# A change to a kernel

A Trainium2 kernel in Tile. Each change is traced through the code before it is run; then its result is given, and at the end why.

## The inputs

From the reference program:

~~~python
D_MODEL = 1024
BATCH = 1
SEQ = 512
DEPTH = 1
EPS = 1e-5
SSD_EXPAND = 2
D_SSD = SSD_EXPAND * D_MODEL
SSD_HEAD_DIM = 64
SSD_HEADS = D_SSD // SSD_HEAD_DIM
SSD_GROUPS = 4
SSD_STATE = 128
SSD_CONV = 4
SSD_CHUNK = 128
D_CONV_IN = D_SSD + 2 * SSD_GROUPS * SSD_STATE
POOL_WINDOWS = (2, 4, 8, 16)
N_POOL_GROUPS = len(POOL_WINDOWS)
D_POOL = D_MODEL
POOL_GROUP_DIM = D_POOL // N_POOL_GROUPS
N_BRANCHES = 2
IN_SPLITS = (D_SSD, D_CONV_IN, SSD_HEADS, D_POOL, N_BRANCHES * D_MODEL)
D_IN_PROJ = sum(IN_SPLITS)
N_EXPERTS = 32
TOP_K = 4
D_EXPERT = D_MODEL
SWIGLU_LIMIT = 7.0
SWIGLU_ALPHA = 1.702
MOE_BLOCK = 128
kernel_name = 'hybrid_ssd_pool_moe_adaln_block'
_first_inputs = setup_inputs
~~~

## The kernel

This version passes the check below. Parts that the changes do not touch are left out, as marked.

~~~python
from contextlib import ExitStack
import numpy as np
import concourse.bass as bass
import concourse.tile as tile
from concourse import mybir
from concourse._compat import with_exitstack
F32 = mybir.dt.float32
F32R = mybir.dt.float32r
BF16 = mybir.dt.bfloat16
I32 = mybir.dt.int32
U32 = mybir.dt.uint32
AF = mybir.ActivationFunctionType
ALU = mybir.AluOpType
AX = mybir.AxisListType
PSUM = bass.MemoryType.PSUM
DRAM = bass.MemoryType.DRAM
P = 128
D = 1024
T = 512
NB = 4
KD = 8
NH = 32
NE = 32
EPS = 1e-5
LIM = 7.0
ALPHA = 1.702
C_ID, C_TRI, C_IOTA, C_RC, C_P, C_P5, C_B, C_PM, C_NP = 0, 128, 256, 385, 449, 450, 451, 455, 457
C_KR, C_KC, C_BD, C_CAP, C_H = 458, 490, 491, 495, 527
C_N = 528
C_STRI, C_E = 528, 656
C_ALL = 688
Q_CW, Q_CB, Q_SN, Q_PS, Q_NM, Q_C, Q_NF, Q_DS = 0, 96, 120, 136, 144, 152, 160, 168
Q_N = 184
R_AL, R_DB, R_BR = 0, 32, 64
R_N = 96
FIXED, SMALL = 1, 15
def room(r):
    return 192 if r == NE - 1 else 64 if FIXED <= r < FIXED + SMALL else P
def order_of_ranks():
    s, f = iter(range(FIXED, FIXED + SMALL)), iter(range(FIXED + SMALL, NE - 1))
    kinds = [s, s] + [f, s] * 5 + [None, s] + [f, s] * 5 + [f] * 5 + [s, s]
    return list(range(FIXED)) + [next(k) if k else NE - 1 for k in kinds]
@with_exitstack
def hybrid_block(ctx: ExitStack, tc: tile.TileContext, cst, cols, rows, xt, xf, wad0, wada, bada,
# ... lines 45 to 47 left out
    V, S, G, TE, SP = nc.vector, nc.scalar, nc.gpsimd, nc.tensor, nc.sync
    sb = ctx.enter_context(tc.tile_pool(name="sb", bufs=1))
    pm = ctx.enter_context(tc.tile_pool(name="pm", bufs=4, space=PSUM))
    dr = ctx.enter_context(tc.tile_pool(name="dr", bufs=1, space=DRAM))
    uid = [0]
    def T_(tag, cols_, dt=F32, parts=P):
        uid[0] += 1
        return sb.tile([parts, cols_], dt, tag=tag, name=f"{tag}_{uid[0]}")
    def bank(tag="mm"):
        uid[0] += 1
        return pm.tile([P, 512], F32, tag=tag, name=f"{tag}_{uid[0]}")
    class Halves:
        def __init__(self, tag):
            self.t, self.i = T_(tag, 1024), -1
        def __call__(self):
            self.i += 1
            o = self.i % 2 * 512
            return self.t[:, o:o + 512]
    class Rot:
        def __init__(self, tags):
            self.tags, self.i = tags, -1
        def __call__(self, cols_=512, dt=F32, parts=P):
            self.i += 1
            return T_(self.tags[self.i % len(self.tags)], cols_, dt, parts)
    def stt(out_, in0, s, in1, op0, op1):
        V.scalar_tensor_tensor(out_, in0, s, in1, op0, op1)
    def tt(out_, in0, in1, op):
        V.tensor_tensor(out_, in0, in1, op=op)
    def split(hi, lo, src):
        S.activation(hi, src, AF.Copy)
        V.tensor_tensor(lo, src, hi.bitcast(F32), op=ALU.subtract)
# ... lines 79 to 104 left out
    def load(src, tag=None, n=2048):
        r = T_(tag, n) if tag else raw(n)
        SP.dma_start(r, src)
        return r
    wh_rot, wl_rot = Rot(["wh0", "wh1"]), Rot(["wl0", "wl1"])
    def load_split(src, m=2048, r=None):
        r = r or load(src, n=m)
        hi, lo = wh_rot(m, F32R), wl_rot(m, F32R)
        for i in range(0, m, 1024):
            split(hi[:, i:i + 1024], lo[:, i:i + 1024], r[:, i:i + 1024])
        return hi, lo
# ... lines 116 to 124 left out
    ada_w.append([load(wad0[1, i], t) for i, t in enumerate(("r3", "r4"))])
    us.append(load(wu[1]))
    ada_w[1] += [load(wad0[1, i + 2], t) for i, t in enumerate(("S4", "S5"))]
    def xk(k):
        return xT[k // 4][:, (k % 4) * 512:(k % 4 + 1) * 512]
# ... lines 130 to 133 left out
    E = T_("E", 32, F32R)
# ... lines 135 to 140 left out
    y_d = dr.tile([T + P, D], F32, name="y_d")
    def ada_bias(ps, groups):
        for j, g in enumerate(groups):
            TE.matmul(ps[j * 32:(j + 1) * 32, :], E[0:64, g:g + 1].bitcast(F32).to_broadcast([64, 32]), b12.bitcast(F32),
                      start=True, stop=False)
    def rows_to_cols(row, n=4):
        pc = bank("ss")
        for i in range(4):
            TE.transpose(pc[:, i * 32 * n:(i + 1) * 32 * n], row[0:32 * n, i * P:(i + 1) * P], ident[0:32 * n, 0:32 * n])
        return pc[:, 0:P * n].rearrange("p (i j x) -> p j i x", i=4, j=n)[:, :, :, 0]
    def by4(t):
        return t.rearrange("p (j i) -> p j i", i=4)
# ... lines 153 to 161 left out
    S.activation(rstd, ssq, AF.Sqrt, bias=eps1, scale=1.0 / D)
# ... lines 163 to 167 left out
    def hh(k):
        return hhT[k // 4][:, (k % 4) * 512:(k % 4 + 1) * 512]
    def hl(k):
        return hlT[k // 4][:, (k % 4) * 512:(k % 4 + 1) * 512]
# ... lines 172 to 185 left out
    def make_h0(hf, sc):
        for k in range(4 * hf, 4 * hf + 4):
            sh_, sc_ = sc[:, k % 4:k % 4 + 1], sc[:, 4 + k % 4:5 + k % 4]
            if k % 2:
                S.activation(xk(k), xk(k), AF.Identity, scale=sc_, bias=sh_)
            else:
                V.tensor_scalar(xk(k), xk(k), sc_, sh_, op0=ALU.mult, op1=ALU.add)
            split(hh(k), hl(k), xk(k))
    def proj(ps, wh, wl, ks=range(KD)):
        for k in ks:
            a, b = wh[:, k * P:(k + 1) * P], wl[:, k * P:(k + 1) * P]
            TE.matmul(ps, a, hh(k), start=k == 0, stop=False)
            TE.matmul(ps, a, hl(k), start=False, stop=False)
            TE.matmul(ps, b, hh(k), start=False, stop=k == KD - 1)
# ... lines 200 to 202 left out
    wu2.append(load_split(None, r=us[1]))
    first = [[(bank("mm"), whi[:, i:i + 1024], wlo[:, i:i + 1024]) for i in (0, 1024)] for whi, wlo in wu2]
    def first_products(pair, ks):
        for k in ks:
            for f in first[pair]:
                proj(*f, [k])
# ... lines 209 to 216 left out
    GV = T_("GV", NB * NE * 3, BF16)
# ... lines 218 to 224 left out
    def early():
        zt = T_("q15", 512)
        V.memset(zt, 0.0)
        for n in range(2):
            G.dma_start(y_d[T:T + P, n * 512:(n + 1) * 512], zt)
        SP.dma_start(wrt, wr)
        br = raw(1536)
        for r in range(4):
            SP.dma_start(br[r * 32:(r + 1) * 32, :], ball[:, (r // 2) * 1536:(r // 2 + 1) * 1536])
        S.activation(bt, br, AF.Copy)
        for r in (32, 96):
            V.tensor_tensor(bt[r:r + 32, :], br[r:r + 32, :], bt[r:r + 32, :].bitcast(F32), op=ALU.subtract)
    def v3(ap):
        return ap.rearrange("p (c h) -> p c h", c=NB)
    def rowb(o):
        return rw[:, o:o + NH].unsqueeze(1).to_broadcast([P, NB, NH])
    dt, negA, a2 = T_("dt", P), T_("negA", NH), T_("a2", 2 * P)
    ac, dte, eac, cdk = T_("ac", P), T_("dte", P), T_("eac", P), T_("cdk", P)
    AH = T_("AH", 512, F32R, parts=64)
    def make_dt():
        w = load(wdt, n=256)
        ps = bank("mm")
# ... lines 247 to 259 left out
        S.activation(da, da, AF.Exp, scale=-1.0)
        V.tensor_scalar(dq, da, 2.0, None, op0=ALU.add)
# ... lines 262 to 287 left out
    mod_d = dr.tile([8, 512], F32, name="mod_d")
    colf = T_("colf", 16)
    lb = T_("lb", NE)
    accs = []
    def other_ada(r, tag):
        acc = T_(tag, 512)
        for hf in range(2):
            w = load(wada[r, hf])
            for k in range(4):
                kk = hf * 4 + k
                wk = w[:, k * 512:(k + 1) * 512]
                if kk == 0:
                    V.tensor_scalar(acc, wk, ca[:, 0:1], None, op0=ALU.mult)
                else:
                    stt(acc, wk, ca[:, kk:kk + 1], acc, ALU.mult, ALU.add)
        accs.append(acc)
    def ada_rows(r0, scales):
        n = len(scales)
        ps = bank("mm")
# ... lines 307 to 317 left out
    def router_weights():
        pl_ = bank("ss")
        for k in range(KD):
            TE.matmul(pl_[:, 0:NE], colf[:, k:k + 1].to_broadcast([P, P]), wrt[:, k * NE:(k + 1) * NE], start=k == 0, stop=k == KD - 1)
        tt(lb, pl_[:, 0:NE], rw[:, R_BR:R_BR + NE], ALU.add)
        stt(colf[:, 8:16], colf[:, 8:16], 1.0, qc[:, Q_NF:Q_NF + 8], ALU.add, ALU.mult)
        tt(wrt.rearrange("p (k e) -> p k e", k=KD), wrt.rearrange("p (k e) -> p k e", k=KD),
           colf[:, 8:16].unsqueeze(2).to_broadcast([P, KD, NE]), ALU.mult)
    yp_d = dr.tile([KD, P, 512], F32, name="yp_d")
    ys_d = dr.tile([KD, P, 512], F32, name="ys_d")
# ... lines 328 to 330 left out
    def ph(k):
        return p2h[k // 4][:, (k % 4) * 512:(k % 4 + 1) * 512]
    def pl(k):
        return p2l[k // 4][:, (k % 4) * 512:(k % 4 + 1) * 512]
    u_rot, s_rot = Rot(["q4", "q5"]), Rot(["q6", "q7", "q8"])
    pph, ppl = Rot(["q9", "q10", "q11", "q12"]), Rot(["q13", "q14", "q15", "q16"])
    def pooled(ps, gi):
# ... lines 338 to 346 left out
        m = s_rot()
        stt(m[:, win:512], s[:, win:512], 1.0 / win, u[:, win:512], ALU.mult, ALU.subtract)
        tt(m[:, 0:win], s[:, 0:win], cs[:, C_RC + gi * 16:C_RC + gi * 16 + win], ALU.mult)
        tt(m[:, 0:win], m[:, 0:win], u[:, 0:win], ALU.subtract)
        hi, lo = pph(512, F32R), ppl(512, F32R)
        split(hi, lo, m)
        return hi, lo
    def pool_out(gi, pp):
        for o in range(2):
# ... lines 356 to 363 left out
            pc = qc[:, Q_PS + f:Q_PS + f + 1]
            S.activation(ph(f), ps, AF.Copy, scale=pc)
            stt(pl(f), ps, pc, ph(f).bitcast(F32), ALU.mult, ALU.subtract)
    before = None
    for gi in range(4):
        if gi < 2:
            pss = [f[0] for f in first[gi]]
        else:
            whi, wlo = load_split(wu[gi])
            pss = [bank("mm") for i in range(2)]
            for i in range(2):
                proj(pss[i], whi[:, i * 1024:(i + 1) * 1024], wlo[:, i * 1024:(i + 1) * 1024])
        if gi == 1:
            wplh, wpll = T_("r3", 2048, F32R), T_("r4", 2048, F32R)
            split(wplh, wpll, load(wpl))
        if before:
            pool_out(*before)
        before = gi, [pooled(ps, gi) for ps in pss]
    make_dt()
    pool_out(*before)
    for jj in range(4):
        whi, wlo = load_split(wpo[jj])
        for i in range(2):
# ... lines 387 to 394 left out
            st = st_rot()
            S.activation(st, ps, AF.Copy)
            SP.dma_start(yp_d[j], st)
        other_ada(jj, ("q9", "q10", "q13", "q14")[jj])
    V.tensor_copy(by4(colf[:, 0:8]), rows_to_cols(ada_rows(0, [0.5, 0.5, 1.0, 1.0]))[:, 2:4])
    th_rot, eac_rot = Rot(["q7"]), Rot(["q4", "q5"])
    dec_rot, xw_rot, H_rot = Rot(["q8", "q9", "q10"]), Rot(["q13", "q14"]), Rot(["q11", "q12", "q15"])
    def conv(ps, j, acc):
        S.activation(acc, ps, AF.Identity, scale=cwh[:, j * 4 + 3:j * 4 + 4], bias=cwh[:, Q_CB + j:Q_CB + j + 1])
        for s in (1, 2, 3):
            stt(acc[:, s:512], ps[:, 0:512 - s], cwh[:, j * 4 + 3 - s:j * 4 + 4 - s], acc[:, s:512], ALU.mult, ALU.add)
        t = th_rot()
        S.activation(t, acc, AF.Tanh)
        stt(acc, t, 1.0, acc, ALU.add, ALU.mult)
    def c3(ap):
        return ap.rearrange("p (c l) -> p c l", c=NB)
    def hb(src, g8, n, c=None):
        v = v3(src)
        if c is None:
            return v[:, :, g8:g8 + n].unsqueeze(3).to_broadcast([P, NB, n, 64])
        return v[:, c, g8:g8 + n].unsqueeze(2).to_broadcast([P, n, 64])
    def h4(ap):
        return ap.rearrange("p c (h q) -> p c h q", q=64)
    def h3(ap):
        return ap.rearrange("p (h q) -> p h q", q=64)
    bcs, xys, zs = {}, {}, {}
    def proj_bc(g):
# ... lines 422 to 429 left out
        for c in range(NB):
            TE.transpose(pb[:, c * P:(c + 1) * P], Bf[:, c * P:(c + 1) * P], ident)
        S.activation(Bt, pb, AF.Copy)
        pcb = bank("ss")
        for c in range(NB):
            TE.matmul(pcb[:, c * P:(c + 1) * P], Bf[:, c * P:(c + 1) * P], Cf[:, c * P:(c + 1) * P], start=True, stop=True)
        tt(c3(CB), c3(pcb), tri.unsqueeze(1).to_broadcast([P, NB, P]), ALU.mult)
        bcs[g] = (Cf, Bt, CB)
    def proj_xs(g):
        Xd, y = T_("S4", 2048), T_("S5", 2048)
        for ii in range(2):
            whi, wlo = load_split(wx[g * 3 + 1 + ii])
            for i2 in range(2):
# ... lines 443 to 448 left out
                for c in range(NB):
                    TE.transpose(px[:, c * P:(c + 1) * P], xs[:, c * P:(c + 1) * P], ident)
                fs = slice(i * P, (i + 1) * P)
                hs = 8 * g + 2 * i
                tt(h4(c3(Xd)[:, :, fs]), h4(c3(px)), hb(dt, hs, 2), ALU.mult)
        xys[g] = (Xd, y)
    def proj_z(g):
        z = T_(("S6", "r4")[g % 2], 2048)
        for ii in range(2):
            whi, wlo = load_split(wz[g * 2 + ii])
            for i2 in range(2):
                ps = bank("mm")
                proj(ps, whi[:, i2 * 1024:(i2 + 1) * 1024], wlo[:, i2 * 1024:(i2 + 1) * 1024])
                zc = z[:, (ii * 2 + i2) * 512:(ii * 2 + i2 + 1) * 512]
                S.activation(zc, ps, AF.Tanh, scale=0.5)
                stt(zc, zc, 1.0, ps, ALU.add, ALU.mult)
        zs[g] = z
    yhl = {}
    def ssd(g):
        (Cf, Bt, CB), (Xd, y), z = bcs[g], xys[g], zs[g]
        Hs = [None]
        for c in range(NB - 1):
            xw = xw_rot()
            tt(h3(xw), h3(c3(Xd)[:, c, :]), hb(dte, 8 * g, 8, c), ALU.mult)
            pst = bank("ss")
            TE.matmul(pst, Bt[:, c * P:(c + 1) * P], xw, start=True, stop=True)
            H = H_rot()
            if c == 0:
                S.activation(H, pst, AF.Copy)
            else:
                tt(h3(H), h3(Hs[c]), hb(cdk, 8 * g, 8, c), ALU.mult)
                tt(H, H, pst, ALU.add)
            Hs.append(H)
        for hp in range(4):
            decs, eCs = [], []
            for h2 in range(2):
                hg = 8 * g + hp * 2 + h2
                pseg = bank("ss")
                TE.matmul(pseg, E[0:64, hg:hg + 1].to_broadcast([64, P]), AH, start=True, stop=True)
                dec, eC = dec_rot(), eac_rot()[:, 0:384]
                for c in range(NB):
                    S.activation(dec[:, c * P:(c + 1) * P], pseg[:, c * P:(c + 1) * P], AF.Relu, scale=-1.0,
                                 bias=ac[:, c * NH + hg:c * NH + hg + 1])
                S.activation(eC, pseg[:, P:512], AF.Exp)
                S.activation(dec, dec, AF.Exp, scale=-1.0)
                tt(dec, dec, CB, ALU.mult)
                tt(eC, eC, Cf[:, P:512], ALU.mult)
                decs.append(dec)
                eCs.append(eC)
            py = bank("ss")
            for c in range(NB):
                cc = slice(c * P, (c + 1) * P)
                hs = [slice(hp * P + h2 * 64, hp * P + h2 * 64 + 64) for h2 in range(2)]
                for h2 in range(2):
                    TE.matmul(py[h2 * 64:(h2 + 1) * 64, cc], c3(Xd)[:, c, hs[h2]], decs[h2][:, cc], start=True, stop=c == 0)
                for h2 in range(2 if c else 0):
                    TE.matmul(py[h2 * 64:(h2 + 1) * 64, cc], Hs[c][:, hs[h2]], eCs[h2][:, (c - 1) * P:c * P], start=False, stop=True)
            fs = slice(hp * 512, (hp + 1) * 512)
            f = 4 * g + hp
            stt(y[:, fs], y[:, fs], qc[:, Q_DS + f:Q_DS + f + 1], py, ALU.mult, ALU.add)
# ... lines 509 to 513 left out
        for c in range(NB):
            TE.matmul(pss[:, c:c + 1], z[:, c * P:(c + 1) * P], ones[:, 0:1], start=True, stop=True)
        ss4 = T_("ss4", 4)
        S.activation(ss4, pss[:, 0:4], AF.Sqrt, bias=eps4, scale=1.0 / 512.0)
        V.reciprocal(ss4, ss4)
        prs = bank("ss")
        for c in range(NB):
            TE.matmul(prs[:, c * P:(c + 1) * P], ss4[:, c:c + 1].to_broadcast([P, P]), ident, start=True, stop=True)
        yh, yl = T_("S7", 2048, F32R), T_("S8", 2048, F32R)
        for i in range(4):
            fs = slice(i * 512, (i + 1) * 512)
            stt(y[:, fs], y[:, fs], qc[:, Q_SN + 4 * g + i:Q_SN + 4 * g + i + 1], prs, ALU.mult, ALU.mult)
            split(yh[:, fs], yl[:, fs], y[:, fs])
        yhl[g] = (yh, yl)
    def ssd_out(g, sink):
        yh, yl = yhl[g]
        for jh in range(2):
            whi, wlo = load_split(wso[g * 2 + jh])
            for j4 in range(4):
                ps = bank("mm")
                for i in range(4):
                    c0 = (j4 * 4 + i) * P
                    a, b = whi[:, c0:c0 + P], wlo[:, c0:c0 + P]
                    fs = slice(i * 512, (i + 1) * 512)
                    TE.matmul(ps, a, yh[:, fs], start=i == 0, stop=False)
                    TE.matmul(ps, a, yl[:, fs], start=False, stop=False)
                    TE.matmul(ps, b, yh[:, fs], start=False, stop=i == 3)
                sink(jh * 4 + j4, ps)
    def add_up(g):
        def f(j, ps):
            st = st_rot()
            S.activation(st, ps, AF.Copy)
            if g == 0:
                G.dma_start(ys_d[j], st)
            else:
                G.dma_start(ys_d[j], st, accum_op=ALU.add)
        return f
    gt_rot = Rot(["q6", "q7"])
    def gate(whi, wlo, i):
        ps = bank("mm")
        proj(ps, whi[:, i * 1024:(i + 1) * 1024], wlo[:, i * 1024:(i + 1) * 1024])
        t = gt_rot()
        S.activation(t, ps, AF.Tanh, scale=0.5)
        return t
    proj_bc(0)
    proj_xs(0)
    other_ada(4, "q6")
    proj_z(0)
    other_ada(5, "q16")
    V.tensor_copy(by4(colf[:, 8:16]), rows_to_cols(ada_rows(4, [1.0, 1.0]), 2))
    for g in range(3):
        ssd(g)
# ... lines 566 to 568 left out
        if g < 2:
            other_ada(6 + g, ("q6", "q16")[g])
        if g == 1:
            ada_rows(6, [1.0, 1.0])
        ssd_out(g, add_up(g))
    ssd(3)
    mpt = [T_("S6", 2048), T_("bc0", 2048)]
    def mp(j):
        return mpt[j // 4][:, (j % 4) * 512:(j % 4 + 1) * 512]
# ... lines 578 to 587 left out
    def ysum(j):
        return yst[j // 4][:, (j % 4) * 512:(j % 4 + 1) * 512]
    def last(j, ps):
        SP.dma_start(ysum(j), ys_d[j])
        tt(ysum(j), ysum(j), ps, ALU.add)
    ssd_out(3, last)
    gam = [T_("q11", 512), T_("q12", 512)]
    gaf = [T_("q8", 512), T_("q9", 512)]
    for n in range(2):
# ... lines 597 to 600 left out
    for j in range(KD):
# ... lines 602 to 606 left out
        for i in range(2):
            fs = slice(j * 256, (j + 1) * 256)
            split(mhT[i][:, fs], mlT[i][:, fs], t[:, i * 256:(i + 1) * 256])
    x2t = [T_("S0", 2048), T_("S1", 2048)]
    x2 = [x2t[b // 2][:, (b % 2) * D:(b % 2 + 1) * D] for b in range(NB)]
    for b in range(NB):
        SP.dma_start(x2[b], xt[b * P:(b + 1) * P, :])
    def weights(e):
        def of(w, lo_, hi_):
            return w[e, lo_:hi_, :] if isinstance(e, int) else w[bass.ds(e, 1), lo_:hi_, :].squeeze(0)
        return dict(wu=lambda k: of(wgu, k * P, (k + 1) * P), got={},
                    wd=lambda c: of(wdn, c * 256, (c + 1) * 256).rearrange("(k p) d -> p k d", p=P))
    order = order_of_ranks()
    big = order.index(NE - 1)
    tab, wts, rk = {}, {}, {}
    def weights_of(u):
        if u not in wts:
            wts[u] = weights(order[u] if u < FIXED else
                             SP.value_load(rk["eidi"][0:1, order[u]:order[u] + 1], min_val=0, max_val=NE - 1))
        return wts[u]
    ring, kept = ["bc0", "S4", "S5", "r0", "r1", "r2", "S7", "r3"], ["S0", "S8"]
    nload = [0, 0]
    wsp = []
    def fetch(w, kind, k, t=None):
        if t is None:
            t = ring.pop(0)
            if t not in ("S7", "r3"):
                ring.append(t)
        r = T_(t, 2048)
        SP.dma_start(r if kind == "wu" else r.rearrange("p (k d) -> p k d", k=2), w[kind](k))
        return r
    def eload(w, kind, k):
        return w["got"].pop((kind, k), None) or fetch(w, kind, k)
    def esplit(r):
        if not wsp:
            wsp.extend([T_(f"w{p}{i}", 2048, F32R) for i in range(2)] for p in "hl")
        i, o = nload[1] // 2 % 2, nload[1] % 2 * 1024
        nload[1] += 1
        hi, lo = (w[i][:, o:o + 1024] for w in wsp)
        if nload[1] <= 4:
            V.tensor_copy(hi[:, 0:1], sts[0]["ixf"])
            V.tensor_copy(lo[:, 0:1], sts[0]["ixf"])
        split(hi, lo, r)
        return hi, lo
    sts, xs_ = {}, {}
    ahead = []
    h_d = dr.tile([T, D], F32, name="h_d")
    xet = T_("S6", 2048)
    G.memset(xet, 0.0)
    xe2 = [xet[:, 0:D], xet[:, D:2 * D]]
    ss2, r2 = T_("ss2", 2 * NB), T_("rst", NB)
    lg, mx, ix = T_("lg", NB * NE), T_("mx", NB * 8), T_("ix", NB * 8, U32)
    xr_rot, xg_rot, h_rot = Rot(["q10", "q15", "q16"]), Rot(["q5", "q6", "q7"]), Rot(["S2", "S3"])
    plg = bank("ss")
    Mb, posm = T_("Mb", NB * NE, BF16), T_("posm", NB * NE)
    oh = T_("q4", 512)
    mxv, ixv = mx.rearrange("p (b k) -> p b k", b=NB), ix.rearrange("p (b k) -> p b k", b=NB)
    ohv = oh.rearrange("p (b k e) -> p b k e", b=NB, k=4)
    ohe = oh.rearrange("p (b k e) -> p b e k", b=NB, k=4)
    def make_h(b):
        h = h_rot(1024)
        S.activation(h, x2[b], AF.Copy, scale=r2[:, b:b + 1])
        S.dma_start(h_d[b * P:(b + 1) * P, :], h)
    def route(b):
        tt(ohv[:, b], i32c.unsqueeze(1).to_broadcast([P, 4, NE]), ixv[:, b, 0:4].unsqueeze(2).to_broadcast([P, 4, NE]), ALU.is_equal)
        bs = slice(b * NE, (b + 1) * NE)
        with nc.allow_low_precision("sums of zeros and ones"):
            V.tensor_reduce(Mb[:, bs], ohe[:, b], axis=AX.X, op=ALU.add)
        po = plg[:, P + b * NE:P + (b + 1) * NE]
        for b2 in range(b + 1):
            TE.matmul(po, strib if b2 == b else onesb, Mb[:, b2 * NE:(b2 + 1) * NE], start=b2 == 0, stop=b2 == b)
        stt(posm[:, bs], po, 1.0, Mb[:, bs], ALU.add, ALU.mult)
    def prefetch(i0, i1):
        w = weights_of(0)
        for i in range(i0, i1):
            w["got"]["wu" if i < KD else "wd", i % KD] = fetch(w, "wu" if i < KD else "wd", i % KD, kept[i - KD] if i >= KD else None)
    prefetch(0, 3)
    for n in range(2):
        w2 = [load_split(wo[n * 2 + hf]) for hf in range(2)]
        if n == 1:
            prefetch(3, 6)
        for b in range(NB):
            ps = bank("mm")
            for k in range(KD):
                ks = slice((k % 4) * 512, (k % 4 + 1) * 512)
                a, bb = w2[k // 4][0][:, ks], w2[k // 4][1][:, ks]
                mo = k * 256 + b % 2 * P
                mh_, ml_ = mhT[b // 2][:, mo:mo + P], mlT[b // 2][:, mo:mo + P]
                TE.matmul(ps, mh_, a, start=k == 0, stop=False)
                TE.matmul(ps, mh_, bb, start=False, stop=False)
                TE.matmul(ps, ml_, a, start=False, stop=k == KD - 1)
            t = xg_rot()
            tt(t, ps, gam[n], ALU.mult)
            xs = x2[b][:, n * 512:(n + 1) * 512]
            tt(xs, xs, t, ALU.add)
            pt = bank("ss")
            for k in range(4):
                TE.transpose(pt[:, k * P:(k + 1) * P], xs[:, k * P:(k + 1) * P], ident)
            xr = xr_rot()
            S.activation(xr, pt, AF.Copy)
            S.activation(t, xs, AF.Square, accum_out=ss2[:, 2 * b + n:2 * b + n + 1])
            be = slice(b * NE, (b + 1) * NE)
            for k in range(4):
                kk = n * 4 + k
                TE.matmul(plg[:, be], xr[:, k * P:(k + 1) * P], wrt[:, kk * NE:(kk + 1) * NE], start=k == 0, stop=k == 3)
            if n == 0:
                V.tensor_copy(lg[:, be], plg[:, be])
                continue
            rb = r2[:, b:b + 1]
            tt(rb, ss2[:, 2 * b:2 * b + 1], ss2[:, 2 * b + 1:2 * b + 2], ALU.add)
            S.activation(rb, rb, AF.Sqrt, bias=eps1, scale=1.0 / D)
            V.reciprocal(rb, rb)
            tt(lg[:, be], plg[:, be], lg[:, be], ALU.add)
            stt(lg[:, be], lg[:, be], rb, lb, ALU.mult, ALU.add)
            V.max(mx[:, b * 8:(b + 1) * 8], lg[:, be])
            V.max_index(ix[:, b * 8:(b + 1) * 8], mx[:, b * 8:(b + 1) * 8], lg[:, be])
            make_h(b)
            SP.dma_start(y_d[b * P:(b + 1) * P, :], x2[b])
            route(b)
            if b == 1:
                prefetch(6, 9)
    if probe:
        for b in range(NB):
            SP.dma_start(out[b * P:(b + 1) * P, :], x2[b])
        return
    pcn = bank("ss")
    for b in range(NB):
        TE.matmul(pcn[:, 0:NE], onesb, Mb[:, b * NE:(b + 1) * NE], start=b == 0, stop=b == NB - 1)
    e4, sm, cnt = T_("e4", 4 * NB), T_("sm", NB), T_("cnt", NE)
    e4v = e4.rearrange("p (b k) -> p b k", b=NB)
    posv = posm.rearrange("p (b e) -> p b e", b=NB)
    gt = T_("q5", P)
    def gates():
        V.tensor_copy(cnt, pcn[:, 0:NE])
        tt(e4v, mxv[:, :, 0:4], mxv[:, :, 0:1].to_broadcast([P, NB, 4]), ALU.subtract)
        S.activation(e4, e4, AF.Exp)
        V.tensor_reduce(sm, e4v, axis=AX.X, op=ALU.add)
        V.reciprocal(sm, sm)
        tt(e4v, e4v, sm.unsqueeze(2).to_broadcast([P, NB, 4]), ALU.mult)
        tt(ohv, ohv, e4v.unsqueeze(3).to_broadcast([P, NB, 4, NE]), ALU.mult)
        V.tensor_reduce(v3(gt), ohe, axis=AX.X, op=ALU.add)
    def rank():
        w = T_("q16", 512)
        kr, lt, cc, kc, rc = w[:, 384:416], w[:, 416:448], w[:, 448:449], w[:, 449:450], w[:, 450:451]
        pc = bank("ss")
        ms = T_("q12", 5 * NE, BF16)
        with nc.allow_low_precision("sums of zeros and ones"):
            V.tensor_reduce(ms[:, P:P + NE], Mb.rearrange("p (b e) -> p e b", b=NB), axis=AX.X, op=ALU.add)
        V.tensor_copy(v3(ms[:, 0:P]), ms[:, P:P + NE].unsqueeze(1).to_broadcast([P, NB, NE]))
        TE.matmul(pc[:, 0:1], ms[:, 0:P], onesb[:, 0:1], start=True, stop=True)
        stt(kr, cnt, float(NE), cs[:, C_KR:C_KR + NE], ALU.mult, ALU.add)
        V.tensor_copy(cc, pc[:, 0:1])
        stt(kc, cc, float(NE), cs[:, C_KC:C_KC + 1], ALU.mult, ALU.add)
        V.tensor_scalar(lt, kr, kc, None, op0=ALU.is_lt)
        V.tensor_reduce(rc, lt, axis=AX.X, op=ALU.add)
        RM = T_("E", NE, F32R)
        V.tensor_scalar(RM, i32c, rc, None, op0=ALU.is_equal)
        bd = w[:, 256:384]
        tt(v3(bd), RM.bitcast(F32).unsqueeze(1).to_broadcast([P, NB, NE]),
           cs[:, C_BD:C_BD + NB].unsqueeze(2).to_broadcast([P, NB, NE]), ALU.mult)
        rk.update(w=w, RM=RM, bd=bd, cc=cc)
    def turn_routing():
        w, RM = rk["w"], rk["RM"].bitcast(F32)
        pt = bank("ss")
        TE.transpose(pt[:, 0:P], posm, ident)
        TE.transpose(pt[:, P:2 * P], gt, ident)
        TE.matmul(pt[:, 256:288], cs[0:32, C_PM:C_PM + 1].to_broadcast([32, P]), RM[0:32, :], start=True, stop=True)
        TE.matmul(pt[:, 288:320], rk["cc"][0:32, :].to_broadcast([32, P]), RM[0:32, :], start=True, stop=True)
        S.activation(w[:, 0:256], pt[:, 0:256], AF.Copy)
        t = T_("lg", P)
        V.tensor_copy(t[:, 0:64], pt[:, 256:320])
        rk.update(eid=t[:, 0:NE], cnt=t[:, NE:2 * NE], tmp=t[:, 64:128], eidi=T_("mx", NE, I32))
        V.tensor_copy(rk["eidi"], pt[:, 256:288])
    def permute():
        w = rk["w"]
        pp = bank("ss")
        TE.matmul(pp[:, 0:P], w[:, 0:P], rk["bd"], start=True, stop=True)
        TE.matmul(pp[:, P:2 * P], w[:, P:2 * P], rk["bd"], start=True, stop=True)
        pos = T_("posm", P)
        V.tensor_copy(pos, pp[:, 0:P])
        g = w[:, 384:512]
        V.tensor_copy(g, pp[:, P:2 * P])
        for c in range(3):
            V.tensor_copy(GVv[:, :, :, c], v3(g))
            if c < 2:
                tt(v3(g), v3(g), GVv[:, :, :, c], ALU.subtract)
        rk["pos"] = pos.rearrange("p (b e) -> p b e", b=NB)
    def overflow_table():
        cap = cs[:, C_CAP:C_CAP + NE]
        ex, dcap, deid = rk["tmp"][:, 0:NE], rk["tmp"][:, NE:2 * NE], rk["eid"]
        nbk, tmp = T_("nbk", NE), T_("tmpe", NE)
        tt(ex, rk["cnt"], cap, ALU.subtract)
        V.tensor_scalar(nbk, ex, 0.0, None, op0=ALU.is_gt)
        for lim in (128.0, 256.0, 384.0):
# ... lines 801 to 804 left out
        V.memset(dcap, 0.0)
        tt(dcap[:, 0:NE - 1], cap[:, 1:NE], cap[:, 0:NE - 1], ALU.subtract)
        stt(dcap, nbk, -128.0, dcap, ALU.mult, ALU.add)
        tt(tmp[:, 0:NE - 1], deid[:, 1:NE], deid[:, 0:NE - 1], ALU.subtract)
        V.memset(tmp[:, NE - 1:NE], 0.0)
        le = T_("q16", 512)
        lev = le.rearrange("p (u e) -> p u e", u=16)
        tt(lev, ce.unsqueeze(1).to_broadcast([P, 16, NE]), iota[:, 0:16].unsqueeze(2).to_broadcast([P, 16, NE]), ALU.is_le)
        ruf, euf, ubase, eui, novi = T_("ruf", 16), T_("euf", 16), T_("ubase", 16), T_("eui", 16, I32), T_("novi", 1, I32)
        V.tensor_reduce(ruf, lev, axis=AX.X, op=ALU.add)
        V.tensor_scalar(ruf, ruf, float(NE - 1), None, op0=ALU.min)
        V.tensor_copy(novi, ce[:, NE - 1:NE])
        lew = T_("q15", 512)
        lwv = lew.rearrange("p (u e) -> p u e", u=16)
        tt(lwv, lev, dcap.unsqueeze(1).to_broadcast([P, 16, NE]), ALU.mult)
        V.tensor_reduce(ubase, lwv, axis=AX.X, op=ALU.add)
        stt(ubase, iota[:, 0:16], 128.0, ubase, ALU.mult, ALU.add)
        V.tensor_scalar(ubase, ubase, float(room(0)), None, op0=ALU.add)
        tt(lwv, lev, tmp.unsqueeze(1).to_broadcast([P, 16, NE]), ALU.mult)
        V.tensor_reduce(euf, lwv, axis=AX.X, op=ALU.add)
        V.tensor_copy(eui, euf)
        return ruf, euf, ubase, eui, novi
    x_rot, a_rot = Rot(["S2", "S3"]), Rot(["S7", "r3"])
    g_rot, t_rot, l_rot = Rot(["q4", "q5"]), Rot(["q6", "q7"]), Rot(["q10", "q15"])
    turned_rot = Rot(["q11"])
    class Op:
        def __init__(self, t, half):
            self.t, self.half = t, half
            if half:
                self.c = [t[:, k % 4 * P + k // 4 * 64:k % 4 * P + k // 4 * 64 + 64] for k in range(KD)]
            else:
                self.h, self.l = ([t[:, r * 1024 + k * P:r * 1024 + (k + 1) * P] for k in range(KD)] for r in range(2))
    def op_of(rot, half):
        return Op(rot(512) if half else rot(2048, F32R), half)
    h_d2, y_d2 = (d.rearrange("t (h n) -> (t h) n", h=2) for d in (h_d, y_d))
    def slots(i, pos, half, xe):
# ... lines 841 to 848 left out
        ps = bank("ss")
# ... lines 850 to 863 left out
        if i != 0:
            G.indirect_dma_start(xe, None, src, bass.IndirectOffsetOnAxis(ap=idx, axis=0), bounds_check=lim, oob_is_err=False)
        st.update(idx=idx, ixf=ix_[:, 0:1])
        return st
    def slot_gates(st, gv, ps=None):
        ps = ps or st["ps"]
        for b in range(NB):
            TE.matmul(ps[:, 2:5], st["s4"][:, b * P:(b + 1) * P], gv(b), start=b == 0, stop=b == NB - 1)
        st["gate"] = T_(f"gate_{st['n']}", 1)
        V.tensor_reduce(st["gate"], ps[:, 2:5], axis=AX.X, op=ALU.add)
    def turn_tile(src, tag="ss"):
        pt = bank(tag)
        for k in range(4):
            TE.transpose(pt[:, k * P:(k + 1) * P], src[:, k * P:(k + 1) * P], ident)
        return pt
    def norm_cols(out_, pt, k0, w):
        for k in range(4):
            for i in range(P // w):
                f = k0 + k + 4 * i
                o = slice(k * P + i * w, k * P + (i + 1) * w)
                S.activation(out_[:, o], pt[:, o], AF.Identity, scale=colf[:, 8 + f:9 + f], bias=colf[:, f:f + 1])
    def turn(st, rot):
        x = op_of(rot, st["half"])
        if st["half"]:
            norm_cols(x.t, turn_tile(st["xe"], "mm"), 0, 64)
            return x
        for n in range(2):
            a, b = x.t[:, n * 512:(n + 1) * 512], x.t[:, 1024 + n * 512:1024 + (n + 1) * 512]
            t = turned_rot()
            norm_cols(t, turn_tile(st["xe"][:, n * 512:(n + 1) * 512], "mm"), 4 * n, P)
            split(a, b, t)
        return x
    def rows_of(ps, n):
        return ps[n // 2][n % 2 * 64:n % 2 * 64 + 64, :]
    def biases(x, ps, sel, n0):
        for n in range(len(ps) * (2 if x.half else 1)):
            r, c = (n0 + n) // 3 * 64, (n0 + n) % 3 * 512
            one, rows = sel[r:r + 64, :], bt[r:r + 64, c:c + 512]
            if x.half:
                TE.matmul(rows_of(ps, n), one.bitcast(F32).to_broadcast([64, 64]), rows.bitcast(F32), start=True, stop=False)
            else:
                TE.matmul(ps[n], one.to_broadcast([64, P]), rows, start=True, stop=False)
    def products(x, ps, k, hl, o, n0=0):
        stop = k == KD - 1
        if x.half:
            for i in range(2):
                TE.matmul(rows_of(ps, n0 + i), x.c[k], hl[:, o + i * 512:o + (i + 1) * 512], start=False, stop=stop)
            return
        hi, lo = hl
        for i in range(2):
            p, h, l = ps[n0 + i], hi[:, i * 512:(i + 1) * 512], lo[:, i * 512:(i + 1) * 512]
            TE.matmul(p, x.h[k], h, start=False, stop=False)
            TE.matmul(p, x.h[k], l, start=False, stop=False)
            TE.matmul(p, x.l[k], h, start=False, stop=stop)
    def pieces(r, full):
        for o in (0, 1024):
            yield o, esplit(r[:, o:o + 1024]) if full else None
    def up(xs, sel, w, hooks):
        pss = [[bank("ss" if i else "mm") for _ in range(2 if x.half else 4)] for i, x in enumerate(xs)]
        for x, ps in zip(xs, pss):
            biases(x, ps, sel, 0)
        for k in range(KD):
            r = eload(w, "wu", k)
            for o, hl in ahead.pop(0) if ahead else pieces(r, not xs[0].half):
                for x, ps in zip(xs, pss):
                    products(x, ps, k, r if x.half else hl, o, o // 512)
            for f in hooks.get(k, ()):
                f()
        return pss
    def down(aTs, sel, w, hooks):
        pss = [[bank("ss") for _ in range(1 if aT.half else 2)] for aT in aTs]
        for aT, ps in zip(aTs, pss):
            biases(aT, ps, sel, 4)
        for c in range(4):
            r = eload(w, "wd", c)
            for k2, (o, hl) in enumerate(pieces(r, not aTs[0].half)):
                for aT, ps in zip(aTs, pss):
                    products(aT, ps, c * 2 + k2, r if aT.half else hl, o)
            for f in hooks.get(c, ()):
                f()
        return pss
    def act_rows(pg, pl_):
        g, t, l = g_rot(), t_rot(), l_rot()
        V.tensor_scalar(g, pg, LIM, None, op0=ALU.min)
        S.activation(t, g, AF.Tanh, scale=ALPHA / 2)
        V.tensor_scalar(l, pl_, LIM, -LIM, op0=ALU.min, op1=ALU.max)
        stt(t, t, 1.0, g, ALU.add, ALU.mult)
        stt(l, l, 1.0, t, ALU.add, ALU.mult)
        return l
    def act_turn(l, aT, n):
        pt = turn_tile(l)
        if aT.half:
            S.activation(aT.t, pt, AF.Copy, scale=0.5)
            return
        a, b = aT.t[:, n * 512:(n + 1) * 512], aT.t[:, 1024 + n * 512:1024 + (n + 1) * 512]
        S.activation(a, pt, AF.Copy, scale=0.5)
        stt(b, pt, 0.5, a.bitcast(F32), ALU.mult, ALU.subtract)
    def acts(ps, aT):
        h = len(ps) // 2
        return [lambda n=n: act_turn(act_rows(ps[n], ps[n + h]), aT, n) for n in range(h)]
    def send(ps, st, tag="y"):
        half, y = st["half"], T_(tag, 512 if st["half"] else 1024)
        for n, p in enumerate(ps):
            yn = y[:, n * 512:(n + 1) * 512]
            S.activation(yn, p, AF.Copy, scale=st["gate"])
            G.tensor_tensor(yn, yn, gaf2[0] if half else gaf[n], op=ALU.mult)
        dst, lim = (y_d2, 2 * (T + P) - 1) if half else (y_d, T + P - 1)
        G.indirect_dma_start(dst, bass.IndirectOffsetOnAxis(ap=st["idx"], axis=0), y, None, bounds_check=lim, compute_op=ALU.add)
    def spread(ps, st):
        half, w = st["half"], 512 * len(ps)
        c, sT, y = x_rot(2 * w, F32R), T_(("q10", "q15")[st["n"] % 2], 512, F32R), T_("y", w)
        V.tensor_scalar(sT, io512[0], st["ixf"], None, op0=ALU.is_equal)
        for n, p in enumerate(ps):
            ns = slice(n * 512, (n + 1) * 512)
            stt(y[:, ns], p, st["gate"], gaf2[0] if half else gaf[n], ALU.mult, ALU.mult)
            split(c[:, ns], c[:, w + n * 512:w + (n + 1) * 512], y[:, ns])
        if half:
            return [(sT[n * 64:(n + 1) * 64, :], [c[n * 64:(n + 1) * 64, r * 512:(r + 1) * 512] for r in range(2)]) for n in range(2)]
        return [(sT, [c[:, r * 1024 + n * 512:r * 1024 + (n + 1) * 512] for r in range(2)]) for n in range(2)]
    sums = [(b, n) for b in range(NB) for n in range(2)]
    opened = []
    def add_part(i, j):
        b, n = sums[j]
        sT, cr = parts[i][n]
        for r in range(2):
            TE.matmul(opened[j], sT[:, b * P:(b + 1) * P], cr[r], start=i + r == 0, stop=i + r == 2)
    def open_sums(j0, j1):
        for j in range(j0, j1):
            opened.append(bank("mm" if len(opened) < 4 else "ss"))
            add_part(0, j)
    rf, fin = T_("rf", 4 * NB), []
    def warm():
        S.activation(rf[0:64, 0:1], parts[0][0][1][0][:, 0:1].bitcast(F32), AF.Sqrt, scale=0.0, bias=eps1[0:64, :])
        fin.extend([T_("q12", 512), T_("b12", 512)])
        for n in range(2):
            SP.dma_start(fin[n], nfin[n * 512:(n + 1) * 512].partition_broadcast(P))
    def tabled(u):
# ... lines 1001 to 1006 left out
        V.tensor_scalar(eo, i32c, ec[:, 1:2], None, op0=ALU.is_equal)
        gvt = T_("q16", 512)
        pv = gvt[:, 0:P].rearrange("p (b e) -> p b e", b=NB)
        tt(pv, rk["pos"], eo.unsqueeze(1).to_broadcast([P, NB, NE]), ALU.mult)
        V.tensor_reduce(pu, pv, axis=AX.X, op=ALU.add)
        V.tensor_scalar(pu, pu, ub, None, op0=ALU.subtract)
        gvx = gvt[:, P:P + 384].rearrange("p (b c e) -> p b c e", b=NB, c=3)
        for b in range(NB):
# ... lines 1015 to 1018 left out
        V.tensor_scalar(eT, cs[:, C_PM:C_PM + 2], ec[:, 0:1], None, op0=ALU.is_equal)
        return dict(pos=lambda b: pu[:, b:b + 1], gv=lambda b: gvu[:, b * 3:(b + 1) * 3], sel=eT[:, 0:1], **weights(ev))
    def pos_of(u):
        pv = posv if u < FIXED else rk["pos"]
        return lambda b: pv[:, b, order[u]:order[u] + 1]
    def gv_of(u):
        return lambda b: GVv[:, b, order[u], :]
    def sel_of(u):
        return rk["RM"][:, order[u]:order[u] + 1]
    def prep(u):
        if u < NE:
            sts[u] = slots(u, pos_of(u), room(order[u]) == 64, xe2[u % 2])
            if u >= FIXED:
                slot_gates(sts[u], gv_of(u))
    def turned(u):
        if u < NE:
            xs_[u] = [turn(sts[u], x_rot)]
    def prep_x():
        pu, xx = T_("pu", 4), T_("q16", 512)
        G.memset(xx, 0.0)
        V.tensor_scalar(pu, rk["pos"][:, :, NE - 1], 128.0, None, op0=ALU.subtract)
        sts["x"] = slots("x", lambda b: pu[:, b:b + 1], True, xx)
        slot_gates(sts["x"], gv_of(big))
    def turned_x():
        xs_[big].append(turn(sts["x"], Rot(["q12"])))
    def first_gates():
        for u in range(FIXED):
            slot_gates(sts[u], gv_of(u), bank("ss"))
    def first_rows():
        x, s0 = Op(x_rot(2048, F32R), False), T_("q13", 512)
        pg = [bank("mm") for _ in range(2)]
        for p in pg:
            TE.matmul(p, strib[:, 0:1].to_broadcast([P, P]), onesb[:, 0:1].to_broadcast([P, 512]), start=True, stop=False)
        for b in range(NB):
            o = s0[:, b * P:(b + 1) * P]
            V.tensor_scalar(o, iota1, posv[:, b, 0:1], r2[:, b:b + 1], op0=ALU.is_equal, op1=ALU.mult)
            for k in range(KD):
                TE.matmul(pg[k // 4][:, k % 4 * P:(k % 4 + 1) * P], x2[b][:, k * P:(k + 1) * P], o, start=False, stop=b == NB - 1 and k % 4 == 3)
        for n in range(2):
            t = T_(("q11", "q12")[n], 512)
            for k in range(4):
                f, ks = n * 4 + k, slice(k * P, (k + 1) * P)
                S.activation(x.h[f], pg[n][:, ks], AF.Identity, scale=colf[:, 8 + f:9 + f], bias=colf[:, f:f + 1])
                V.tensor_scalar(t[:, ks], pg[n][:, ks], colf[:, 8 + f:9 + f], colf[:, f:f + 1], op0=ALU.mult, op1=ALU.add)
            tt(x.t[:, 1024 + n * 512:1024 + (n + 1) * 512], t, x.t[:, n * 512:(n + 1) * 512].bitcast(F32), ALU.subtract)
        xs_[0] = [x]
    gaf2, io512 = [], []
    def late():
        tab.update(zip(("ruf", "euf", "ubase", "eui", "novi"), overflow_table()))
        gaf2.append(T_("q13", 512))
        for n in range(2):
            S.dma_start(gaf2[0][n * 64:(n + 1) * 64, :], mod_d[6 + n].partition_broadcast(64))
        io512.append(T_("q14", 512))
        for b in range(NB):
            V.tensor_scalar(io512[0][:, b * P:(b + 1) * P], iota, float(b * P), None, op0=ALU.add)
    first_rows()
    prep(0)
    prefetch(9, 10)
    ring[0:0] = ["r4", "S1"]
    gates()
    rank()
    ahead.append(list(pieces(weights_of(0)["got"]["wu", 0], True)))
    extra = {0: {0: [turn_routing], 1: [permute], 2: [lambda: prep(1)], 6: [first_gates, lambda: prep(2)]},
             1: {6: [late]}}
    prev, parts, pend, begin = None, [], [], []
    for u in range(NE + 1):
        hooks = {}
        if u < NE:
            w, sel = weights_of(u), sel_of(u)
            pre = {k: list(f) for k, f in extra.get(u, {}).items()}
            if u != 0:
                pre.setdefault(0, []).append(lambda: prep(u + 2))
            if u == big - 2:
                pre.setdefault(4, []).append(prep_x)
            if pend:
                pre[1] = pend + pre.get(1, [])
                pend = []
            for n, f in enumerate(begin):
                pre[n] = [f] + pre.get(n, [])
            begin = []
            pss = up(xs_[u], sel, w, pre)
            aTs = [op_of(a_rot, xs_[u][0].half)]
            hooks = {n: [f] for n, f in enumerate(acts(pss[0], aTs[0]))}
            if u == big:
                aTs.append(op_of(Rot(["b12"]), True))
                lx = act_rows(*pss[1])
                hooks[0].insert(0, lambda: act_turn(lx, aTs[1], 0))
            hooks[2] = hooks.get(2, []) + [lambda: turned(u + 1)]
            if u == big - 1:
                hooks[3] = hooks.get(3, []) + [turned_x]
        if u == NE:
            hooks = {0: [warm, lambda: open_sums(0, 3)], 1: [lambda: open_sums(3, 5)], 2: [lambda: open_sums(5, 7)]}
        if prev is None:
            ls = [act_rows(pss[0][n], pss[0][n + 2]) for n in range(2)]
            begin = [lambda n=n, l=l, a=aTs[0]: act_turn(l, a, n) for n, l in enumerate(ls)]
            turned(1)
        else:
            v, aT0 = prev
            if v == 0:
                ring.extend(kept)
            psd = down(aT0, sel_of(v), weights_of(v), hooks)
            if u >= NE - 1:
                parts.append(spread(psd[0], sts[v]))
            else:
                send(psd[0], sts[v])
                if len(psd) > 1:
                    pend.append(lambda p=psd[1]: send(p, sts["x"], "q16"))
        if u < NE:
            prev = (u, aTs)
# ... lines 1128 to 1134 left out
    def norm(b, ot, src):
        rb = rf[:, 4 * b:4 * b + 3]
        for n in range(2):
            S.activation(ot[:, n * 512:(n + 1) * 512], src[n], AF.Square, accum_out=rb[:, n:n + 1])
        tt(rb[:, 2:3], rb[:, 0:1], rb[:, 1:2], ALU.add)
        S.activation(rb[:, 2:3], rb[:, 2:3], AF.Sqrt, bias=eps1, scale=1.0 / D)
        V.reciprocal(rb[:, 2:3], rb[:, 2:3])
        for n in range(2):
            stt(ot[:, n * 512:(n + 1) * 512], src[n], rb[:, 2:3], fin[n], ALU.mult, ALU.mult)
        SP.dma_start(out[b * P:(b + 1) * P, :], ot)
    o_rot = Rot(["y", "S2", "S3", "S6"])
    for b in range(NB):
        tn = [t0[b][:, n * 512:(n + 1) * 512] for n in range(2)]
# ... lines 1148 to 1151 left out
    with tc.For_i(0, nov, 1) as i:
        w = tabled(bass.ds(i, 1))
        xet = T_("S6", 2048)
        G.memset(xet, 0.0)
        st = slots(0, w["pos"], False, xet[:, 0:D])
        slot_gates(st, w["gv"])
        x = turn(st, x_rot)
# ... lines 1159 to 1193 left out
def _layout(i):
    A = np.ascontiguousarray
    def tiles(w):
        return w.reshape(KD, P, w.shape[1] // P, P).transpose(2, 1, 0, 3)
    def pairs(t):
        return t.reshape(-1, 2, P, 1024).transpose(0, 2, 1, 3).reshape(-1, P, 2048)
    def halves(w):
        n = w.shape[1] // 512
        return w.reshape(2, 4, P, n, 512).transpose(3, 0, 2, 1, 4).reshape(n, 2, P, 2048)
    x, w_in = i["x"][0], i["w_in"][0]
    fcol = lambda v: v.reshape(-1, P).T
    cols = np.concatenate([
        i["conv_w"][0].reshape(4, 24, P).transpose(2, 1, 0).reshape(P, 96), fcol(i["conv_b"][0]),
# ... lines 1207 to 1210 left out
    d = dict(
# ... lines 1212 to 1216 left out
        wdt=A(w_in[:, 5120:5152].reshape(KD, P, NH).transpose(1, 0, 2).reshape(P, 256)),
        wu=A(pairs(tiles(w_in[:, 5152:6176]))),
        wg=A(pairs(tiles(w_in[:, 6176:8224]))),
        wso=A(i["w_ssd_out"][0].reshape(4, 4, P, 2, 4, P).transpose(0, 3, 2, 4, 1, 5).reshape(8, P, 2048)),
# ... lines 1221 to 1228 left out
_NAMES = ["cst", "cols", "rows", "xt", "xf", "wad0", "wada", "bada", "wx", "wz", "wdt", "wu", "wg", "wso", "wpl", "wpo", "wo",
          "nfin", "wr", "ball", "wgu", "wdn"]
def kernel(**inputs):
    import concourse.bacc as bacc
    from concourse.bass_utils import run_bass_kernel_spmd
    arrays = _layout({k: np.asarray(v) for k, v in inputs.items()})
    nc = bacc.Bacc("TRN2", target_bir_lowering=False, num_devices=1)
    args = [nc.dram_tensor(f"in_{n}", arrays[n].shape, mybir.dt.from_np(arrays[n].dtype), kind="ExternalInput").ap()
            for n in _NAMES]
    args.append(nc.dram_tensor("out_0", (T, D), F32, kind="ExternalOutput").ap())
    with tile.TileContext(nc) as tc:
        hybrid_block(tc, *args)
    r = run_bass_kernel_spmd(nc, [{f"in_{n}": arrays[n] for n in _NAMES}], core_ids=[0])
    return r.results[0]["out_0"].reshape(1, T, D)
~~~

## The check

Each version is built for the chip and then run in the instruction-level simulator with its race detector on. The run must end, and the outputs must be finite and agree with the reference within bounds. A version can fail by a data race, a semaphore race, a deadlock, NaN or inf, wrong values, a read of memory that it has not written, or a refusal by the build. The simulator fills memory that was never written with NaN and refuses most reads of bytes that still belong to an earlier tile. Tile gives a tile its slot at its first write; tiles of one tag take their slots in the order in which the code first writes them, while other ready work may be reordered; a deadlock over slots is found when the kernel is built.

## Change 1, to the kernel above

~~~diff
--- before.py
+++ after.py
@@ -644,19 +644,17 @@
         nload[1] += 1
         hi, lo = (w[i][:, o:o + 1024] for w in wsp)
         if nload[1] <= 4:
-            V.tensor_copy(hi[:, 0:1], sts[0]["ixf"])
-            V.tensor_copy(lo[:, 0:1], sts[0]["ixf"])
+            V.tensor_copy(hi[:, 0:1], mark[0])
+            V.tensor_copy(lo[:, 0:1], mark[0])
         split(hi, lo, r)
-        return hi, lo
+        return [[w[:, n:n + 512] for n in (0, 512)] for w in (hi, lo)]
+    mark = []
     sts, xs_ = {}, {}
     ahead = []
     h_d = dr.tile([T, D], F32, name="h_d")
-    xet = T_("S6", 2048)
-    G.memset(xet, 0.0)
-    xe2 = [xet[:, 0:D], xet[:, D:2 * D]]
     ss2, r2 = T_("ss2", 2 * NB), T_("rst", NB)
     lg, mx, ix = T_("lg", NB * NE), T_("mx", NB * 8), T_("ix", NB * 8, U32)
-    xr_rot, xg_rot, h_rot = Rot(["q10", "q15", "q16"]), Rot(["q5", "q6", "q7"]), Rot(["S2", "S3"])
+    xr_rot, xg_rot, ht = Rot(["q10", "q15"]), Rot(["q5", "q6", "q7"]), T_("S3", 2048)
     plg = bank("ss")
     Mb, posm = T_("Mb", NB * NE, BF16), T_("posm", NB * NE)
     oh = T_("q4", 512)
@@ -664,7 +662,7 @@
     ohv = oh.rearrange("p (b k e) -> p b k e", b=NB, k=4)
     ohe = oh.rearrange("p (b k e) -> p b e k", b=NB, k=4)
     def make_h(b):
-        h = h_rot(1024)
+        h = ht[:, b % 2 * D:(b % 2 + 1) * D]
         S.activation(h, x2[b], AF.Copy, scale=r2[:, b:b + 1])
         S.dma_start(h_d[b * P:(b + 1) * P, :], h)
     def route(b):
@@ -680,7 +678,18 @@
         w = weights_of(0)
         for i in range(i0, i1):
             w["got"]["wu" if i < KD else "wd", i % KD] = fetch(w, "wu" if i < KD else "wd", i % KD, kept[i - KD] if i >= KD else None)
+    def first_piece():
+        r = weights_of(0)["got"]["wu", 0]
+        f, y = T_("S6", 2048, F32R), T_("y", 1024, F32R)
+        lo = [T_("q14", 512, F32R), T_("q16", 512, F32R)]
+        split(f[:, 0:1024], f[:, 1024:2048], r[:, 0:1024])
+        S.activation(y, r[:, 1024:2048], AF.Copy)
+        for i in range(2):
+            tt(lo[i], r[:, 1024 + i * 512:1536 + i * 512], y[:, i * 512:(i + 1) * 512].bitcast(F32), ALU.subtract)
+        ahead.append([(0, [[f[:, o + i * 512:o + (i + 1) * 512] for i in range(2)] for o in (0, 1024)]),
+                      (1024, [[y[:, i * 512:(i + 1) * 512] for i in range(2)], lo])])
     prefetch(0, 3)
+    first_piece()
     for n in range(2):
         w2 = [load_split(wo[n * 2 + hf]) for hf in range(2)]
         if n == 1:
@@ -737,7 +746,6 @@
     posv = posm.rearrange("p (b e) -> p b e", b=NB)
     gt = T_("q5", P)
     def gates():
-        V.tensor_copy(cnt, pcn[:, 0:NE])
         tt(e4v, mxv[:, :, 0:4], mxv[:, :, 0:1].to_broadcast([P, NB, 4]), ALU.subtract)
         S.activation(e4, e4, AF.Exp)
         V.tensor_reduce(sm, e4v, axis=AX.X, op=ALU.add)
@@ -754,6 +762,7 @@
             V.tensor_reduce(ms[:, P:P + NE], Mb.rearrange("p (b e) -> p e b", b=NB), axis=AX.X, op=ALU.add)
         V.tensor_copy(v3(ms[:, 0:P]), ms[:, P:P + NE].unsqueeze(1).to_broadcast([P, NB, NE]))
         TE.matmul(pc[:, 0:1], ms[:, 0:P], onesb[:, 0:1], start=True, stop=True)
+        V.tensor_copy(cnt, pcn[:, 0:NE])
         stt(kr, cnt, float(NE), cs[:, C_KR:C_KR + NE], ALU.mult, ALU.add)
         V.tensor_copy(cc, pc[:, 0:1])
         stt(kc, cc, float(NE), cs[:, C_KC:C_KC + 1], ALU.mult, ALU.add)
@@ -911,7 +920,7 @@
             return
         hi, lo = hl
         for i in range(2):
-            p, h, l = ps[n0 + i], hi[:, i * 512:(i + 1) * 512], lo[:, i * 512:(i + 1) * 512]
+            p, h, l = ps[n0 + i], hi[i], lo[i]
             TE.matmul(p, x.h[k], h, start=False, stop=False)
             TE.matmul(p, x.h[k], l, start=False, stop=False)
             TE.matmul(p, x.l[k], h, start=False, stop=stop)
@@ -1054,13 +1063,14 @@
             V.tensor_scalar(o, iota1, posv[:, b, 0:1], r2[:, b:b + 1], op0=ALU.is_equal, op1=ALU.mult)
             for k in range(KD):
                 TE.matmul(pg[k // 4][:, k % 4 * P:(k % 4 + 1) * P], x2[b][:, k * P:(k + 1) * P], o, start=False, stop=b == NB - 1 and k % 4 == 3)
+        mark.append(s0[:, T - 1:T])
+        ts = [T_("q11", 512), T_("q12", 512)]
+        for k in range(4):
+            ks = slice(k * P, (k + 1) * P)
+            S.activation(ts[0][:, ks], pg[0][:, ks], AF.Identity, scale=colf[:, 8 + k:9 + k], bias=colf[:, k:k + 1])
+            V.tensor_scalar(ts[1][:, ks], pg[1][:, ks], colf[:, 12 + k:13 + k], colf[:, 4 + k:5 + k], op0=ALU.mult, op1=ALU.add)
         for n in range(2):
-            t = T_(("q11", "q12")[n], 512)
-            for k in range(4):
-                f, ks = n * 4 + k, slice(k * P, (k + 1) * P)
-                S.activation(x.h[f], pg[n][:, ks], AF.Identity, scale=colf[:, 8 + f:9 + f], bias=colf[:, f:f + 1])
-                V.tensor_scalar(t[:, ks], pg[n][:, ks], colf[:, 8 + f:9 + f], colf[:, f:f + 1], op0=ALU.mult, op1=ALU.add)
-            tt(x.t[:, 1024 + n * 512:1024 + (n + 1) * 512], t, x.t[:, n * 512:(n + 1) * 512].bitcast(F32), ALU.subtract)
+            split(x.t[:, n * 512:(n + 1) * 512], x.t[:, 1024 + n * 512:1024 + (n + 1) * 512], ts[n])
         xs_[0] = [x]
     gaf2, io512 = [], []
     def late():
@@ -1072,13 +1082,17 @@
         for b in range(NB):
             V.tensor_scalar(io512[0][:, b * P:(b + 1) * P], iota, float(b * P), None, op0=ALU.add)
     first_rows()
-    prep(0)
     prefetch(9, 10)
     ring[0:0] = ["r4", "S1"]
-    gates()
+    ahead.append(list(pieces(weights_of(0)["got"]["wu", 1], True)))
     rank()
-    ahead.append(list(pieces(weights_of(0)["got"]["wu", 0], True)))
-    extra = {0: {0: [turn_routing], 1: [permute], 2: [lambda: prep(1)], 6: [first_gates, lambda: prep(2)]},
+    xe2 = []
+    def rows_from_here():
+        xet = T_("S6", 2048)
+        G.memset(xet, 0.0)
+        xe2.extend([xet[:, 0:D], xet[:, D:2 * D]])
+    extra = {0: {0: [gates, turn_routing], 1: [rows_from_here, permute], 2: [lambda: prep(1)], 4: [lambda: prep(0)],
+                 6: [first_gates, lambda: prep(2)]},
              1: {6: [late]}}
     prev, parts, pend, begin = None, [], [], []
     for u in range(NE + 1):
~~~

### Trace

1. The hunks in order.
- `esplit`: marker source `sts[0]["ixf"]` becomes `mark[0]`; the return becomes two lists of 512-column views over tags wh0/wh1/wl0/wl1.
- Setup: the early S6 `xet`, its memset and `xe2` go. `xr_rot` drops q16. `h_rot` over S2/S3 becomes one S3 tile `ht` of 2048 columns.
- `make_h`: writes half `b % 2` of `ht`.
- `first_piece`: new, called after `prefetch(0, 3)`. It takes tags S6 (2048), y (1024), q14 and q16 (512 each), all F32R, and appends to `ahead`.
- `gates`/`rank`: the `cnt` copy moves into `rank`.
- `products`: indexes `hi[i], lo[i]`.
- `first_rows`: `mark` is the last column of s0 (q13); q11 and q12 are each filled for one half, then split.
- Main: `prep(0)` and `gates` move into hooks of u=0, `wu` 1 is split ahead, and S6 is taken again by `rows_from_here`.

2. Shapes of the new pair lists. `esplit` gives `[[hi0, hi1], [lo0, lo1]]`, each view [128, 512]. `hi, lo = hl` followed by `hi[i]` matches. In `first_piece`, o=0 gives hi views f[0:512] and f[512:1024], and o=1024 gives lo views f[1024:1536] and f[1536:2048]. The second entry uses y and `lo`. The offsets 0 and 1024 give `o // 512` = 0 and 2, which are the banks `up` expects. The line `products(x, ps, k, r if x.half else hl, o, o // 512)` closes this.

3. Order in `ahead`. First comes `first_piece` (wu 0), then `list(pieces(... ["wu", 1], True))`. In `up`, k=0 pops the first, k=1 the second, k=2 falls to `pieces(r, ...)`. The `got` entries stay until `eload` pops them at k=0 and k=1. The products meet the right weights.

4. Is `mark[0]` written before `esplit` reads it? For b=3 in `first_rows`, `o = s0[:, 384:512]` is written by `V.tensor_scalar`, which includes column 511. The first `esplit` comes after `first_rows()`. The four marked calls are wu 1 (two) and wu 2 (two), all in u=0. The next q13 tile is `gaf2` in `late`, at u=1. Closed. The marked column is overwritten by `split(hi, lo, r)`, so its value cannot reach a product.

5. Operands. `S.activation(y, r[:, 1024:2048], AF.Copy)` is SBUF to SBUF. `tt(lo[i], ...)` subtracts two SBUF tensors starting at partition 0, so both inputs start in the same quadrant, as the Trainium skill's VectorE page asks. The split in `first_rows` reads q11/q12 after both are filled. x.t[:, 0:512] holds h[0..3], x.t[:, 512:1024] holds h[4..7], and the low halves begin at 1024; the layout is as before.

6. S6. `mp(j)` is S6's earlier user, gone once mhT and mlT are made. `f` is read at k=0 of `up` for u=0. `rows_from_here` runs at hook 1, after those matmuls in code order, and nothing that `f` needs comes from the new `xet`. `prep(1)` at hook 2 and `prep(0)` at hook 4 find `xe2` filled. Closed for S6.

7. y and q14. The next y tile is in `send` for v=0 at u=1; the next q14 is `io512` in `late` at u=1. Both come after the k=0 products. Closed.

8. q16. `lo[1]` is first written in `first_piece` by `tt(lo[i], ...)` with i=1. Its last readers are the k=0, offset 1024 products in `up(xs_[0], ...)`: `TE.matmul(p, x.h[k], l, start=False, stop=False)`. Which q16 tiles are first written in between? `xr_rot` no longer names q16, so the loop over wo is clear. But `rank()` runs before the loop over u and contains `w = T_("q16", 512)`, an unchanged line. Pool `sb` has bufs=1, so q16 has one slot.

9. Can `rank`'s tile wait quietly for `lo[1]` to be released? Its first write is `stt(kr, cnt, float(NE), ...)` with `kr = w[:, 384:416]`. That write needs `lo[1]` released, so it needs the four k=0 low-part matmuls' last two, on ps[2] and ps[3]. The question is whether those matmuls depend on `rank`.

10. Follow the dependency. In `up`, `biases(x, ps, sel, 0)` comes before `products`, with x full. It runs `TE.matmul(ps[n], one.to_broadcast([64, P]), rows, start=True, stop=False)` for n = 0..3, where `one` is a slice of `sel`. `sel_of(0)` is `rk["RM"][:, order[0]:order[0] + 1]`, and order[0] = 0. RM is written in `rank` by `V.tensor_scalar(RM, i32c, rc, None, op0=ALU.is_equal)`. `rc` is `w[:, 450:451]`, reduced from `lt`, and `lt` is compared from `kr`; all three are columns of the q16 tile.

11. The chain then closes on itself: kr's write waits for the slot; the slot waits for the products reading `lo[1]`; these accumulate in ps[2] and ps[3] after the bias matmul opens them with start=True; the bias matmul waits for RM; RM waits for rc; rc waits for kr. Each bank's accumulation order is a write-after-write dependency, so reordering ready work cannot lift the products above the biases. `hooks` play no part, since `rank()` is called directly. Before the change q16 was held only by `xr_rot` tiles, whose readers precede `rank`, and wu 0 went to wh0/wl0.

12. Remaining places. `gates` at hook 0 precedes `turn_routing`, which needs gt and reuses tags lg and mx; `cnt` is copied in `rank` before `stt(kr, ...)`. Closed. `prep(0)` at hook 4 reads `posv`, yet `permute` at hook 1 writes a new `T_("posm", P)`, which must wait for that read. `prep(1)` at hook 2 reads that new pos and asks for an "ss" bank ahead of `prep(0)`. Whether `prep(0)`'s posv read waits on `prep(1)` lies in the partly omitted `slots`, so a second cycle stays possible and undecided.

13. S3: `ht` has both halves rewritten at b=2 and b=3 after their h_d stores, which tile dependencies order. The next S3 user is `turned(1)`, after all four. Closed.

14. Weighing: the q16 cycle of steps 8 to 11 rests only on printed lines and holds on every schedule; the posm order of step 12 is merely possible and of the same kind. No operand or space fault was found ahead of it. The forecast is that slot allocation at build time finds no instruction able to proceed, a deadlock.

Verdict before the run: it deadlocks (chance of passing: 3 in 100).

### Result

The version deadlocked.

~~~text
DeadlockException: Deadlock detected!
Tile S6_765_5310 (needed by I-5311, InstMemset from kernel.py::1092) is waiting for a slot of tag 'S6' of pool 'sb' (bufs=1); all of that tag's slots are held by S6_683_4727.
Tile q14_820_5675 (needed by I-5676, InstTensorScalarPtr from kernel.py::1083) is waiting for a slot of tag 'q14' of pool 'sb' (bufs=1); all of that tag's slots are held by q14_685_4729.
Tile q16_754_5246 (needed by I-5253, InstTensorScalarPtr from kernel.py::73) is waiting for a slot of tag 'q16' of pool 'sb' (bufs=1); all of that tag's slots are held by q16_686_4730.
If the tiles on a line above must be live at the same time, raise bufs= for their tag or give some of them another tag.
  line 1253, in kernel: with tile.TileContext(nc) as tc:
~~~

## Trying a fix

Steps 8 to 11 found this fault: q16_686_4730 is `lo[1]`, and q16_754_5246 is `w` in `rank`. The S6 and q14 lines are waits behind the stuck k=0 products. `lo[1]` needs a tag unused until then; step 12's `posm` order is mended too.

~~~diff
--- before.py
+++ after.py
@@ -655,5 +655,5 @@
     ss2, r2 = T_("ss2", 2 * NB), T_("rst", NB)
     lg, mx, ix = T_("lg", NB * NE), T_("mx", NB * 8), T_("ix", NB * 8, U32)
-    xr_rot, xg_rot, ht = Rot(["q10", "q15"]), Rot(["q5", "q6", "q7"]), T_("S3", 2048)
+    xr_rot, xg_rot, ht = Rot(["q10"]), Rot(["q5", "q6", "q7"]), T_("S3", 2048)
     plg = bank("ss")
     Mb, posm = T_("Mb", NB * NE, BF16), T_("posm", NB * NE)
@@ -682,5 +682,5 @@
         r = weights_of(0)["got"]["wu", 0]
         f, y = T_("S6", 2048, F32R), T_("y", 1024, F32R)
-        lo = [T_("q14", 512, F32R), T_("q16", 512, F32R)]
+        lo = [T_("q14", 512, F32R), T_("q15", 512, F32R)]
         split(f[:, 0:1024], f[:, 1024:2048], r[:, 0:1024])
         S.activation(y, r[:, 1024:2048], AF.Copy)
@@ -1092,5 +1092,5 @@
         G.memset(xet, 0.0)
         xe2.extend([xet[:, 0:D], xet[:, D:2 * D]])
-    extra = {0: {0: [gates, turn_routing], 1: [rows_from_here, permute], 2: [lambda: prep(1)], 4: [lambda: prep(0)],
+    extra = {0: {0: [gates, turn_routing], 1: [rows_from_here, lambda: prep(0), permute], 2: [lambda: prep(1)],
                  6: [first_gates, lambda: prep(2)]},
              1: {6: [late]}}
~~~

With `xr_rot` on q10 alone, no q15 tile is first written between `lo[1]` and its k=0 products, so `rank` gets q16 and the biases get RM. Each `xr` waits only for the previous one's matmuls. `prep(0)` reads the old `posm` before `permute` replaces it, and `xe2` is filled by then. No tag is added. The left-out lines of `slots` keep some risk, as does a value or race fault that the build error hid. Chance of passing: 82 in 100.

The patched version passed the check.

The build now gets past the slot cycle and the check passes; the patched version was not run on a chip. This is a cure. It gives up the second `xr` slot and the later place of `prep(0)`. Giving `w` in `rank` the tag q10 might have kept the second slot, but no run tried it, and it rests on the left-out lines; the later place of `prep(0)` also depends on the undecided `posm` order. The first `xr` also waits for an earlier q10 tile. "step 12's `posm` order is mended too" guesses at the left-out `slots`: no run tested that hunk alone.

## Why change 1 failed

The deciding rule is that a one-slot tag passes on only after its holder's last reader, so that reader may not need a value computed in the next tile of the tag. It comes from the stated Tile rules and `bufs=1`. Before the change, `pieces` for wu 0 ran after `rank()` and into the wh and wl tags, so `w` in `rank` waited for no product of the loop over u.

On a chip. The build stops while the instructions are being ordered, so no program exists and nothing reaches a chip.

The trace in hindsight. Steps 8, 10 and 11 decided it.

Step 9 is false in "on ps[2] and ps[3]", and step 11 repeats it. With n0 = 2, `lo[i]` meets `ps[n0 + i]`, so the q16 tile `lo[1]` is read by one matmul, on ps[3]; the matmul on ps[2] reads the q14 tile. The cycle stands.

Step 4 is false in "all in u=0". The two wu 1 calls run in `ahead.append(list(pieces(...)))` before the loop; only the wu 2 pair is in u=0.

Steps 6 and 7 rightly found no cause in S6, y or q14.

Step 12's posm doubt rests on the left-out `slots`. The message names no posm tile, and the patched version moves `prep(0)` ahead of `permute`, so the printed runs leave the doubt undecided.

To carry over. When a change parks early-split operands in one-slot tags until a later matmul, list every tile of those tags first written before that matmul, unchanged helpers included. For each, check whether the matmul, or anything that must run before it, such as the matmul that opens its bank, needs a value computed in that tile, directly or through other tiles.
